# A change to a kernel

A Trainium2 kernel in Tile. Each change is traced through the code before it is run; then its result is given, and at the end why.

## The inputs

From the reference program:

~~~python
D_MODEL = 1024
BATCH = 1
SEQ = 1024
DEPTH = 2
GRID_W = 64
CTX_LEN = 256
EPS = 1e-6
ROPE_THETA = 10000.0
F32 = jnp.float32
A_HEADS = 4
A_QK_DIM = 64
A_V_DIM = 2 * A_QK_DIM
A_WIDTH = A_HEADS * A_V_DIM
A_PROJ = 2 * (A_HEADS * 2 * A_QK_DIM) + A_WIDTH
Q_BLOCK = 128
B_HEADS = 8
B_HEAD = 64
B_WIDTH = B_HEADS * B_HEAD
B_DECAY_LORA = 64
B_AAA_LORA = 64
B_GATE_LORA = 128
B_GN_EPS = 64e-5
B_PROJ = 3 * B_WIDTH + B_DECAY_LORA + B_AAA_LORA + B_GATE_LORA
C_HEADS = 8
C_HEAD = 64
C_WIDTH = C_HEADS * C_HEAD
C_GROUPS = 2
C_REP = C_HEADS // C_GROUPS
C_STATE = 128
C_CONV = 5
C_CHUNK = 128
C_CONV_DIM = C_WIDTH + 2 * C_GROUPS * C_STATE
C_PROJ = C_WIDTH + C_CONV_DIM + 2 * C_HEADS
D_HEADS = 4
D_KEY = 64
D_VAL = 128
D_WIDTH = D_HEADS * D_VAL
D_GATE_LORA = 16
D_GATE_TAU = 16.0
D_CHUNK = 64
D_PROJ = 2 * D_HEADS * D_KEY + 2 * D_WIDTH + D_GATE_LORA
MLP_HIDDEN = 4 * D_MODEL
EVEN_IN = A_PROJ + B_PROJ
ODD_IN = C_PROJ + D_PROJ
MIX_WIDTH = A_WIDTH + B_WIDTH
~~~

The reference program's inputs, by name, type and shape:

~~~text
x: float32 [1, 1024, 1024]
c: float32 [1, 1024]
ctx: float32 [1, 256, 1024]
c_ctx: float32 [1024]
l0_mod_w: float32 [1024, 6144]
l0_mod_b: float32 [6144]
l0_norm1: float32 [1024]
l0_norm2: float32 [1024]
l0_w_in: float32 [1024, 3328]
l0_w_out: float32 [1024, 1024]
l0_mlp_w1: float32 [1024, 4096]
l0_mlp_w2: float32 [4096, 1024]
l0_lam_q1: float32 [64]
l0_lam_k1: float32 [64]
l0_lam_q2: float32 [64]
l0_lam_k2: float32 [64]
l0_subln: float32 [128]
l0_mu: float32 [1792]
l0_w0_f: float32 [512]
l0_w2_f: float32 [64, 512]
l0_w0_b: float32 [512]
l0_w2_b: float32 [64, 512]
l0_a0: float32 [512]
l0_a2: float32 [64, 512]
l0_g2: float32 [128, 512]
l0_k_k: float32 [512]
l0_k_a: float32 [512]
l0_r_k: float32 [512]
l0_lnx_w: float32 [512]
l0_lnx_b: float32 [512]
l1_mod_w: float32 [1024, 6144]
l1_mod_b: float32 [6144]
l1_norm1: float32 [1024]
l1_norm2: float32 [1024]
l1_w_in: float32 [1024, 3104]
l1_w_out: float32 [1024, 1024]
l1_mlp_w1: float32 [1024, 4096]
l1_mlp_w2: float32 [4096, 1024]
l1_conv_w: float32 [5, 1024]
l1_conv_b: float32 [1024]
l1_dt_bias_f: float32 [8]
l1_a_log_f: float32 [8]
l1_dt_bias_b: float32 [8]
l1_a_log_b: float32 [8]
l1_d_skip: float32 [8]
l1_ssm_norm: float32 [512]
l1_gk_up_f: float32 [16, 256]
l1_gk_b_f: float32 [256]
l1_gk_up_b: float32 [16, 256]
l1_gk_b_b: float32 [256]
l1_gla_norm: float32 [128]
final_norm: float32 [1024]
~~~

## The kernel

This version passes the check below. Parts that the changes do not touch are left out, as marked.

~~~python
import math
from contextlib import ExitStack, contextmanager
from itertools import chain, count
import numpy as np
import concourse.bass as bass
import concourse.tile as tile
from concourse import mybir
F32 = mybir.dt.float32
F32R = mybir.dt.float32r
I32 = mybir.dt.int32
AF = mybir.ActivationFunctionType
ALU = mybir.AluOpType
AX = mybir.AxisListType
P = 128
NCTX = 256
NLAT = 1024
NT = NCTX + NLAT
ALL_GROUPS = ((0, 256), (256, 512), (768, 512))
# ... lines 19 to 23 left out
class Net:
    def __init__(self, es, tc, ins):
        self.es, self.tc, self.nc, self.ins = es, tc, tc.nc, ins
        pool = lambda name, bufs=1, **k: es.enter_context(tc.tile_pool(name=name, bufs=bufs, **k))
        self.const = pool("const")
        self.frame(NCTX, NT)
        self.dram = pool("dram", 1, space=DRAM)
        self.nq, self.ps = 0, None
# ... lines 32 to 36 left out
    def last(self, engine):
        return next(i for i in reversed(self.nc.cur_bb.bb.instructions) if i.engine == engine)
    @contextmanager
    def pools(self, **kw):
        with ExitStack() as es:
            for k, b in kw.items():
                setattr(self, k, es.enter_context(self.tc.tile_pool(name=k, bufs=b)))
            yield
    def banks(self, turn, **kw):
        if self.ps:
            self.ps.__exit__(None, None, None)
        self.ps = self.tc.tile_pool(name="ps", bufs=1, space=PSUM)
        self.bank = self.ps.__enter__()
        self.nb, self.turn = kw, turn
# ... lines 51 to 53 left out
        raw = self.wp.tile([P, w], F32, name="wraw", tag="wraw", bufs=self.nw[0])
# ... lines 55 to 59 left out
    def psum(self, n=512, tag=None):
        if tag is None:
            tag = self.turn[self.nq % len(self.turn)]
            self.nq += 1
        return self.bank.tile([P, n], F32, name=tag, tag=tag, bufs=self.nb[tag])
# ... lines 65 to 70 left out
    def split(self, hi, lo, src, eng_hi="v", eng_lo="g"):
        nc = self.nc
        if eng_hi == "a":
            nc.scalar.copy(out=hi, in_=src)
        else:
            nc.vector.tensor_copy(out=hi, in_=src)
        e = nc.gpsimd if eng_lo == "g" else nc.vector
        e.tensor_tensor(out=lo, in0=src, in1=hi.bitcast(F32), op=ALU.subtract)
# ... lines 79 to 92 left out
        for _ in range(iters):
# ... lines 94 to 99 left out
        self.ident = c.tile([P, P], F32, name="ident")
# ... lines 101 to 103 left out
        self.ones = c.tile([P, 1], F32, name="ones")
# ... lines 105 to 109 left out
    def cond(self, c2):
        nc = self.nc
        s = self.const.tile([P, 8, 32], F32, name="silu_c")
        raw = self.const.tile([P, 8, 2], F32, name="c_raw")
# ... lines 114 to 119 left out
        self.silu_c = s
    def mod(self, pool, bufs, modw, modb, which, out):
        nc = self.nc
        for ch in range(4):
            acc = self.psum(256, self.mod_tag)
            for half in range(2):
                for q in range(4):
                    if q % 2 == 0:
                        raw = pool.tile([P, 2, 256], F32, name="mraw", tag="mraw", bufs=bufs)
# ... lines 129 to 131 left out
            row = pool.tile([P, 256], F32, name="modrow", tag="modrow", bufs=1)
# ... lines 133 to 140 left out
    def mods(self, pool, bufs, modw, modb, which, names):
        outs = [self.const.tile([P, 8, 2], F32, name=nm) for nm in names]
        def steps():
            for w, o in zip(which, outs):
                yield from self.mod(pool, bufs, modw, modb, w, o)
        return outs, steps()
    def silu_rows(self, pool, tag):
        nc = self.nc
        rows = pool.tile([P, 2, 1024], F32, name="silu_r")
        for j in range(2):
            for half in range(2):
                ps = self.psum(512, tag)
                for q in range(4):
                    kt = half * 4 + q
                    nc.tensor.matmul(ps[:, q * P : q * P + P], self.silu_c[:, kt, j : j + 1].to_broadcast([P, P]), self.ident,
                                     start=True, stop=True)
                nc.scalar.copy(out=rows[:, j, half * 512 : half * 512 + 512], in_=ps)
        return rows
    def mods_dot(self, pool, rows, bufs, modt, modb, which, names, ctx):
        nc = self.nc
        outs = [self.const.tile([P, 8, 2], F32, name=nm) for nm in names]
        def steps():
            for (t0, w), o, both in zip(which, outs, ctx):
                if not both:
                    nc.gpsimd.memset(o[:, :, 1:2], 0.0)
                for t in range(8):
                    raw = pool.tile([P, 1024], F32, name="mdw", tag="mdw", bufs=bufs)
                    nc.sync.dma_start(out=raw, in_=modt[t0 + t])
                    with self.tc.issue_after(self.last(mybir.EngineType.DVE)):
                        for j in range(1 + both):
                            junk = pool.tile([P, 1024], F32, name="mdj", tag="mdj", bufs=1)
                            nc.vector.tensor_tensor_reduce(out=junk, in0=raw, in1=rows[:, j], scale=1.0, scalar=modb[:, 8 * w + t : 8 * w + t + 1],
# ... lines 173 to 178 stand in the diff
        self.nc.vector.scalar_tensor_tensor(out=out, in0=scale, scalar=1.0, in1=g.unsqueeze(2).to_broadcast([P, 8, 2]),
                                            op0=ALU.add, op1=ALU.mult)
        return out
    def rms_rows(self, pool, xs, g0, gn, eps=1e-6):
        nc = self.nc
        s = slice(g0, g0 + gn)
        nb = gn // P
        tile = lambda nm, bufs: pool.tile([P, 512], F32, name=nm, tag=nm, bufs=bufs)[:, :gn]
        parts = []
        for i, x in enumerate(xs):
            if i < 2:
                sq = tile(f"sq{i}", 1)
                parts.append(sq)
            else:
                sq = tile("lnsq", self.nsq) if self.nsq else tile("adat", self.nadat)
# ... lines 194 to 202 left out
        rs = self.rsqrt_small(pool, ssq, nb, 1.0 / 1024, eps, f"n{nb}")
# ... lines 204 to 244 left out
        for g0, gn in groups:
# ... lines 246 to 255 left out
        for g0, gn in groups:
# ... lines 257 to 260 left out
    def mlp(self, pool, xs, h, w1, w2, gate, groups, aside=iter(()), after=None, wide=None):
        nc = self.nc
        NH = 32
        wide = wide or groups
        hid = {}
        def tile(j):
            w = self.wload(w1[j])
            hh = pool.tile([P, self.nt], F32R, name="hidh", tag="hidh", bufs=3)
            hl = pool.tile([P, self.nt], F32R, name="hidl", tag="hidl", bufs=3)
            def evict(ps, g0, gn):
                r = pool.tile([P, 512], F32, name="relu", tag="relu", bufs=1)[:, :gn]
                nc.scalar.activation(out=r, in_=ps, func=AF.Relu)
                nc.gpsimd.tensor_tensor(out=r, in0=r, in1=r, op=ALU.mult)
                self.split(hh[:, g0 : g0 + gn], hl[:, g0 : g0 + gn], r, eng_lo="v")
            hid[j] = (hh, hl)
            return w, evict
# ... lines 277 to 307 left out
class Rwkv:
# ... lines 309 to 312 left out
        self.kr = [d.tile([10, P, 2, 4, P], F32, name=f"rw_kr{i}") for i in range(2)]
# ... lines 314 to 316 left out
        self.bv = d.tile([4, P, NT], F32, name="rw_bv")
# ... lines 318 to 344 left out
    def pair(self, pool, i, r, kf, v, lora, w2f, w2b, a2, g2):
# ... lines 346 to 351 left out
        for g0, gn in ALL_GROUPS:
# ... lines 353 to 356 left out
        kk = pool.tile([P, NT], F32, name="rw_kk", tag="rw_kk", bufs=1)
        nc.scalar.activation(out=kk, in_=kf, func=AF.Copy, scale=one("k_k"))
        sq = tmp("rw_sq")
        nc.scalar.activation(out=sq, in_=kk, func=AF.Square)
        ss = n.psum(20)
# ... lines 362 to 366 left out
        for g0, gn in ALL_GROUPS:
# ... lines 368 to 380 left out
        bv = tmp("rw_bv")
        for g0, gn in ALL_GROUPS:
# ... lines 383 to 387 left out
        for g0, gn in ALL_GROUPS:
# ... lines 389 to 392 left out
        for d in range(2):
# ... lines 394 to 399 left out
            for b0 in (0, 4, 8):
                nb = min(4, 10 - b0)
# ... lines 402 to 408 left out
        for d, (w2, hw0) in enumerate(((w2f, "hw0f"), (w2b, "hw0b"))):
# ... lines 410 to 423 left out
            E = pool.tile([P, 20, 65], F32, name="rw_E", tag="rw_E", bufs=1)
# ... lines 425 to 429 left out
            for src, e, eng, to in ((kk, E[:, :, 0:64], nc.vector, 0), (kka, Ei, nc.gpsimd, (0, 1)),
# ... lines 431 to 435 left out
                if eng is nc.vector:
                    nc.sync.dma_start(out=self.kr[d][:, :, to, i].rearrange("w p t -> p w t"), in_=t.rearrange("p (w t) -> p w t", t=P))
                    continue
                for rows, slot in zip((slice(0, 64), slice(64, P)), to):
# ... lines 440 to 444 left out
    def natural(d, sw):
        return sw if d == 0 else (1 - sw if sw < 2 else 11 - sw)
    def front(self, sw, o):
# ... lines 448 to 455 stand in the diff
        sc, bt = {}, {}
        o.update(kr=kr, sc=sc, bt=bt)
        for c in range(2):
            for d in range(2):
                tok = slice(c * 64, c * 64 + 64)
                ps = [n.psum(512, "rw") for _ in range(2)]
                for i in range(4):
                    for hh in range(2):
                        rows = slice(64 * hh, 64 * hh + 64)
                        nc.tensor.matmul(ps[hh][:, i * P : i * P + P], bk[d][rows, i, c], kr[d][rows, :, i, tok], start=True, stop=True)
# ... lines 466 to 472 stand in the diff
                    sc[d, c].append(s)
                yield
# ... lines 475 to 481 stand in the diff
        sav = [[T([P, 2, 256], f"sav{hh}", 4) for hh in range(2)] for c in range(2)]
        for c in range(2):
            for hh, rows in enumerate((slice(64, P), slice(0, 64))):
                for d in range(2):
# ... lines 486 to 497 stand in the diff
                sa, sb = o["sc"][d, c]
                for i in range(4):
                    cc = slice(i * 64, i * 64 + 64)
# ... lines 501 to 513 stand in the diff
        for j in range(NB):
            nc.vector.stream_shuffle(out=mr[:, :, j:NB, j], in_=mc[:, :, j:NB], mask=[b + j for b in range(0, 32, NB) for _ in range(NB)])
            if j % 2:
                yield
        uc = T([P, NU, NB], "iuc")
        nc.gpsimd.tensor_copy(out=uc, in_=k["eye8"].unsqueeze(1).to_broadcast([P, NU, NB]))
        pr = T([P, NU, NB], "ipr")
        for t in range(1, NB):
            nc.vector.tensor_tensor(out=pr[:, :, 0 : t + 1], in0=uc[:, :, 0 : t + 1], in1=mr[:, :, t, 0 : t + 1], op=ALU.mult)
# ... lines 523 to 529 stand in the diff
    def inverse(self, o):
        n, nc, k, pool = self.n, self.nc, self.k, self.pool
        NU = 16
        T = lambda shape, nm, bufs=2: pool.tile(shape, F32, name=nm, tag=nm, bufs=bufs)
        of = lambda q: o["sc"][q // 8, q // 4 % 2]
        v = o["v"]
        units = lambda ps: ps.rearrange("p (i t) -> p i t", i=NU)
# ... lines 537 to 543 stand in the diff
                for hh, b, r in quads:
                    nc.tensor.matmul(ps[r, q * 32 : q * 32 + 32], of(q)[hh][r, q % 4, 32 * b : 32 * b + 32], tt[r, q], start=True, stop=True)
            nc.scalar.activation(out=wt, in_=units(ps), func=AF.Copy, scale=-1.0)
            yield
            ps = n.psum(512, "rw")
            for q in range(NU):
                for hh, b, r in quads:
                    nc.tensor.matmul(ps[r, q * 32 : q * 32 + 32], wt[r, q], v[r, q], start=True, stop=True)
            mask = odd(k[f"o{half}"].bitcast(I32).unsqueeze(1)).to_broadcast([P, NU, 16 // half, half])
            nc.vector.copy_predicated(out=odd(v), data=odd(units(ps)), mask=mask)
# ... lines 554 to 560 stand in the diff
            nc.gpsimd.tensor_copy(out=u[r, :, 32:64], in_=v[r])
        ps = n.psum(512, "rw")
# ... lines 563 to 580 stand in the diff
                nc.vector.tensor_copy(out=u[up[hh], :, 32:64], in_=src)
            else:
                nc.scalar.copy(out=u[up[hh], :, 32:64], in_=src)
        o["u"] = u
    def step(self, sw, c, o):
# ... lines 586 to 665 stand in the diff
        ps = n.psum(512, tag)
        nc.tensor.matmul(ps, k["headmean"], flat(yc), start=True, stop=True)
        nc.vector.tensor_tensor(out=flat(yc), in0=flat(yc), in1=ps, op=ALU.subtract)
        nc.scalar.activation(out=t, in_=yc, func=AF.Square)
        yield
        yield
        ss = n.psum(8, tag)
        for i in range(4):
            nc.tensor.matmul(ss[:, 2 * i : 2 * i + 2], t[:, i], k["head2"], start=True, stop=True)
        inv = n.rsqrt_small(pool, ss, 8, 1.0 / 64, 64e-5, f"gn{d}")
# ... lines 676 to 678 left out
        ps = n.psum(512, tag)
        for i in range(4):
            for hh in range(2):
                nc.tensor.matmul(ps[64 * hh : 64 * hh + 64, i * P : i * P + P], inv[:, 2 * i + hh : 2 * i + hh + 1].to_broadcast([P, 64]),
                                 n.ident, start=True, stop=True)
        nc.vector.tensor_tensor(out=flat(yc), in0=flat(yc), in1=ps, op=ALU.mult)
        for i in range(4):
# ... lines 686 to 692 stand in the diff
    def loaded(self, pool, src):
        t = pool.tile([P, 4, P], F32, name="po_l", tag="po_l", bufs=PL)
# ... lines 695 to 701 stand in the diff
        d = net.dram
        mk = lambda nm: [[d.tile([P, NT], F32, name=f"at_{nm}{h}{s}") for s in "hl"] for h in range(4)]
        self.q, self.kk = mk("q"), mk("k")
        self.v = [d.tile([P, 10, P], F32, name=f"at_v{h}") for h in range(4)]
        self.o = d.tile([4, 2, P, NT], F32, name="at_o")
    def project(self, pool, h, W, rope, i):
        self.qk(pool, W(i), h, self.q[i], 0.125, rope)
        self.qk(pool, W(4 + i), h, self.kk[i], 1.0, rope)
# ... lines 710 to 724 left out
    def store(self, pool, t, dst, g0, gn):
        n, nc = self.n, self.nc
        hi = pool.tile([P, 512], F32R, name="at_hi", tag="at_hi", bufs=2)[:, :gn]
        lo = pool.tile([P, 512], F32R, name="at_lo", tag="at_lo", bufs=1)[:, :gn]
# ... lines 729 to 743 left out
    def lam(self, pool, lamv):
# ... lines 745 to 748 left out
        ps = n.psum(2)
        for m in range(2):
            nc.tensor.matmul(ps[:, m : m + 1], pr[:, m : m + 1].to_broadcast([P, P]), n.ones, start=True, stop=True)
        e = pool.tile([P, 2], F32, name="lam_e")
        nc.scalar.activation(out=e, in_=ps, func=AF.Exp)
        nl = pool.tile([P, 1], F32, name="lam_n")
# ... lines 755 to 868 stand in the diff
        rs = n.rsqrt_small(self.pool, ms, 10, 1.0 / 128, 1e-5, "at")
# ... lines 870 to 886 stand in the diff
        self.n, self.nc, self.k = net, net.nc, k
        d = net.dram
# ... lines 889 to 891 left out
        self.bt = d.tile([10, P, 256], F32, name="ss_bt")
        self.cf = d.tile([8, P, 2, P], F32, name="ss_cf")
        self.z = d.tile([4, P, NLAT], F32, name="ss_z")
        self.seen = set()
# ... lines 896 to 916 left out
    def by_token(self, pool, f, dst):
        n, nc = self.n, self.nc
        for b0 in range(0, 10, 4):
            nb = min(4, 10 - b0)
# ... lines 921 to 952 left out
        ps = n.psum(320, "sp")
# ... lines 954 to 957 left out
        nc.scalar.copy(out=self.dt, in_=ps.rearrange("p (w c) -> p w c", c=32)[:, :, 0:16])
# ... lines 959 to 961 left out
        ps = n.psum(480, "sp")
        for s, nm in enumerate(("upto", "from", "all")):
# ... lines 964 to 966 left out
        nc.scalar.copy(out=tot, in_=psv[:, 2])
# ... lines 968 to 975 left out
    def scan(self, pool, ypool):
        n, nc = self.n, self.nc
        self.pool = pool
        T = self.tile
# ... lines 980 to 1011 left out
    def tile(self, shape, nm, bufs=1):
        return self.pool.tile(shape, F32, name=nm, tag=nm, bufs=bufs)
    def intra(self, w):
        n, nc, k, T = self.n, self.nc, self.k, self.tile
# ... lines 1016 to 1040 left out
                nc.tensor.matmul(pd, k["after" if d == 0 else "before"], rl.rearrange("p h t -> p (h t)"), start=d == 0, stop=d == 1)
# ... lines 1042 to 1046 left out
        py = n.psum(512, "mm")
        for hd in range(8):
# ... lines 1049 to 1061 left out
        n, nc, k, T = self.n, self.nc, self.k, self.tile
# ... lines 1063 to 1065 left out
        pe, py = n.psum(512, "sp"), n.psum(512, "mm")
# ... lines 1067 to 1077 left out
    def post(self, w, o):
        n, nc, k, T = self.n, self.nc, self.k, self.tile
        t0 = w * P
        x, z, y = T([P, 4, P], f"su0{w % 2}"), T([P, 4, P], f"su1{w % 2}"), self.y[w]
        nc.sync.dma_start(out=x, in_=self.xf[w])
        nc.sync.dma_start(out=z, in_=self.z[:, :, t0 : t0 + P].rearrange("j p t -> p j t"))
        for j in range(4):
            nc.vector.scalar_tensor_tensor(out=y[:, j], in0=x[:, j], scalar=k["d_skip"][:, j : j + 1], in1=y[:, j], op0=ALU.mult, op1=ALU.add)
        nc.gpsimd.tensor_tensor(out=y, in0=y, in1=z, op=ALU.mult)
        nc.scalar.activation(out=x, in_=y, func=AF.Square)
        ss = n.psum(2, "si")
        for j in range(4):
            nc.tensor.matmul(ss[:, j // 2 : j // 2 + 1], x[:, j], n.ones, start=j % 2 == 0, stop=j % 2 == 1)
        rs = n.rsqrt_small(self.pool, ss, 2, 1.0 / 256, 1e-6, "ss")
        bc = n.psum(256, "si")
        for g in range(2):
            nc.tensor.matmul(bc[:, g * P : g * P + P], rs[:, g : g + 1].to_broadcast([P, P]), n.ident, start=True, stop=True)
        for j in range(4):
            nc.vector.scalar_tensor_tensor(out=y[:, j], in0=y[:, j], scalar=k["ssm_norm"][:, j : j + 1], in1=bc[:, j // 2 * P : j // 2 * P + P],
                                           op0=ALU.mult, op1=ALU.mult)
        n.split(o[0][:, :, t0 : t0 + P], o[1][:, :, t0 : t0 + P], y, "a")
LEVELS = (32, 16, 8, 4, 2, 1)
class Gla:
# ... lines 1101 to 1119 left out
    def values(self, pool, w, h, j):
        n, nc = self.n, self.nc
        def evict(ps, g0, gn):
            t = pool.tile([P, 512], F32, name="zg", tag="zg", bufs=3)[:, :gn]
            nc.scalar.copy(out=t, in_=ps)
            vt = pool.tile([P, 4, P], F32, name="gf_vt", tag="gf_vt", bufs=2)[:, : gn // P]
            ps = n.psum(gn, "ss")
            for b in range(gn // P):
                nc.tensor.transpose(ps[:, b * P : b * P + P], t[:, b * P : b * P + P], n.ident)
            nc.scalar.copy(out=vt, in_=ps.rearrange("p (w f) -> p w f", f=P))
            nc.sync.dma_start(out=self.vt[g0 : g0 + gn, j, :].rearrange("(w p) f -> p w f", p=P), in_=vt)
        n.proj(w, h, ALL_GROUPS, evict)
# ... lines 1132 to 1140 left out
        self.L = {}
# ... lines 1142 to 1234 left out
    def scan(self, pool, keep):
        n, nc = self.n, self.nc
        T = lambda shape, nm, bufs=1: pool.tile(shape, F32, name=nm, tag=nm, bufs=bufs)
# ... lines 1238 to 1244 left out
        R = (slice(0, 64), slice(64, 128))
# ... lines 1246 to 1284 left out
    def post(self, pool, o):
        n, nc, k = self.n, self.nc, self.k
        for h in range(4):
            for s in (slice(0, 512), slice(512, 1024)):
                g = pool.tile([P, 512], F32, name="gp_g", tag="gp_g", bufs=2)
                sq = pool.tile([P, 512], F32, name="gp_sq", tag="gp_sq", bufs=1)
                nc.sync.dma_start(out=g, in_=self.g[h][:, s])
                y = self.y[h][:, s]
                nc.scalar.activation(out=sq, in_=y, func=AF.Square)
                ss = n.psum(4, "si")
                for b in range(4):
                    nc.tensor.matmul(ss[:, b : b + 1], sq[:, b * P : b * P + P], n.ones, start=True, stop=True)
                rs = n.rsqrt_small(pool, ss, 4, 1.0 / 128, 1e-6, "gl")
                bc = n.psum(512, "si")
                for b in range(4):
                    nc.tensor.matmul(bc[:, b * P : b * P + P], rs[:, b : b + 1].to_broadcast([P, P]), n.ident, start=True, stop=True)
                nc.vector.scalar_tensor_tensor(out=y, in0=y, scalar=k["gla_norm"], in1=bc, op0=ALU.mult, op1=ALU.mult)
                nc.vector.tensor_tensor(out=y, in0=y, in1=g, op=ALU.mult)
                n.split(o[h][0][:, s], o[h][1][:, s], y, "a")
                yield
# ... lines 1305 to 1316 left out
NB=8
# ... lines 1318 to 1361 left out
def pack_inputs(inp):
# ... lines 1363 to 1406 left out
    ms = masks(), masks1()
    for l, m in enumerate(ms):
        A[f"cols{l}"], off[f"cols{l}"] = pack(cols[l])
# ... lines 1410 to 1419 stand in the diff
        nc = n.nc
        dma = nc.sync.dma_start
        n.consts(I["ident"], I["sel"])
        k0, k1 = {}, {}
        def packed(pool, k, nm):
            t = pool.tile([P, I[nm].shape[1]], F32, name="t_" + nm)
            dma(out=t, in_=I[nm])
            k.update({s: t[:, a:b] for s, (a, b) in off[nm].items()})
        packed(n.const, k0, "cols0")
        packed(n.const, k1, "cols1")
        n.cond(I["c2"])
        x1 = n.dram.tile([8, P, NLAT], F32, name="x1")
        L = lambda name: tc.tile_pool(name=name, bufs=1)
        R = lambda name: tc.tile_pool(name=name, bufs=1, side="right")
# ... lines 1434 to 1442 left out
        def finish(steps):
            for _ in steps:
                pass
        def mix_steps(xs, w, k0, o, gate, groups, ms=range(8), tags=None):
# ... lines 1447 to 1468 left out
        nc.vector.tensor_scalar(out=k0["subln8"], in0=k0["subln"], scalar1=1.0 - (0.8 - 0.6 * math.exp(0.0)), scalar2=None, op0=ALU.mult)
        rw, at = Rwkv(n, k0), Attn(n, k0)
        mods0 = lambda pool, bufs, which, *names: n.mods(pool, bufs, I["modw0"], k0["mod_b"], which, names)
        with n.pools(wp=1, act=16):
# ... lines 1473 to 1483 left out
            with R("prep") as pp:
                lo = pp.tile([P, 1536], F32, name="lora")
# ... lines 1486 to 1488 left out
                dma(out=rope, in_=I["rope"].rearrange("p (a t) -> p a t", a=2))
                lw = lo[0:64, 0:512], lo[0:64, 512:1024], lo[:, 0:512], lo[:, 1024:1536]
                wdad = rw.shifted(pp, W(24), h, 12, "f_lo")
                gd = rw.shifted(pp, W(25), h, 13, "f_v")
                lr = rw.lora(pp, wdad, gd)
                for i in range(4):
                    kf = rw.shifted(pp, W(16 + i), h, 4 + i, "f_k")
                    r = rw.shifted(pp, W(12 + i), h, i, "f_r")
                    v = rw.shifted(pp, W(20 + i), h, 8 + i, "f_v")
# ... lines 1498 to 1517 stand in the diff
        n.nw = (2, 3)
        n.nadat, n.nsq, n.pool_adds = 2, NSQ, True
        xres = ExitStack()
        xp = xres.enter_context(R("xp"))
        npool = xres.enter_context(R("np"))
        with R("o") as op:
            def loaded(src, i, cuts=(0, NT)):
                t = op.tile([P, 2, NT], F32R, name="o", tag="o", bufs=4)
                for a, b in zip(cuts, cuts[1:]):
                    dma(out=t[:, :, a:b].bitcast(F32), in_=src[i][:, :, a:b].rearrange("s p t -> p s t"))
                return t[:, 0], t[:, 1]
            os = [loaded(rw.o, i, CUTS) for i in range(4)]
# ... lines 1530 to 1532 left out
            os = [loaded(at.o, i) for i in range(4)]
# ... lines 1534 to 1553 left out
        for g0, gn in LAT_GROUPS:
# ... lines 1555 to 1583 left out
        with R("glt") as pp, L("feat") as fp:
            aside = chain(gl.scores(pp, ap), gl.decayed(pp, keep), gl.scan(gls, keep))
# ... lines 1586 to 1655 left out
    I = {k: nc.dram_tensor(f"in_{k}_dram", v.shape, _mybir.dt.float32, kind="ExternalInput").ap() for k, v in arrays.items()}
# ... lines 1657 to 1662 left out
~~~

## The check

Each version is built for the chip and then run in the instruction-level simulator with its race detector on. The run must end, and the outputs must be finite and agree with the reference within bounds. A version can fail by a data race, a semaphore race, a deadlock, NaN or inf, wrong values, a read of memory that it has not written, or a refusal by the build. The simulator fills memory that was never written with NaN and refuses most reads of bytes that still belong to an earlier tile. Tile gives a tile its slot at its first write; tiles of one tag take their slots in the order in which the code first writes them, while other ready work may be reordered; a deadlock over slots is found when the kernel is built. The race detector takes semaphore waits and drains, with what follows from them, as order. Queue order serves between TensorE's matmuls and transposes, except in the row-tile case below; on another engine it does not order a compute instruction's write after an earlier compute instruction's read, whatever the distance. It also counts as data races, when nothing orders them, two engines on one PSUM bank and 32-partition quadrant, reads included; two matmuls from different row tiles of one tiling mode into one bank and quadrant; and two Pool instructions in which different Q7 cores both read or both write the same 16 partitions, the cores being counted from each operand's start partition. A wait on an engine's compute instruction covers its earlier compute instructions. Most reads of SBUF or PSUM bytes last written under another tensor's name are refused, padding included.

## Change 1, to the kernel above

~~~diff
--- before.py
+++ after.py
@@ -173,6 +173,29 @@
                                                            op0=ALU.mult, op1=ALU.add, accum_out=o[:, t, j : j + 1])
                     if t % 2:
                         yield
+        return outs, steps()
+    def mods_mul(self, pool, tag, bufs, modt, modb, which, names):
+        nc, E = self.nc, mybir.EngineType
+        outs = [self.const.tile([P, 8, 2], F32, name=nm) for nm in names]
+        def steps():
+            for j in range(2):
+                row = pool.tile([P, 1024], F32, name="silu_r", tag="silu_r", bufs=1)
+                for half in range(2):
+                    ps = self.psum(512, tag)
+                    for q in range(4):
+                        nc.tensor.matmul(ps[:, q * P : q * P + P], self.silu_c[:, half * 4 + q, j : j + 1].to_broadcast([P, P]), self.ident,
+                                         start=True, stop=True)
+                    nc.scalar.copy(out=row[:, half * 512 : half * 512 + 512], in_=ps)
+                for (t0, w), o in zip(which, outs):
+                    for t in range(8):
+                        raw = pool.tile([P, 1024], F32, name="mdw", tag="mdw", bufs=bufs)
+                        nc.sync.dma_start(out=raw, in_=modt[t0 + t])
+                        with self.tc.issue_after(self.last(E.Pool)), self.tc.issue_after(self.last(E.Activation)):
+                            nc.gpsimd.tensor_tensor(out=raw, in0=raw, in1=row, op=ALU.mult)
+                            nc.scalar.activation(out=raw, in_=raw, func=AF.Copy, accum_out=o[:, t, j : j + 1])
+                        yield
+            for (t0, w), o in zip(which, outs):
+                nc.gpsimd.tensor_tensor(out=o, in0=o, in1=modb[:, 8 * w : 8 * w + 8].unsqueeze(2).to_broadcast([P, 8, 2]), op=ALU.add)
         return outs, steps()
     def mod_gain(self, g, scale, name):
         out = self.const.tile([P, 8, 2], F32, name=name)
@@ -448,8 +471,8 @@
         n, nc, k, pool = self.n, self.nc, self.k, self.pool
         T = lambda shape, nm, bufs=1: pool.tile(shape, F32, name=nm, tag=nm, bufs=bufs)
         bk = [T([P, 4, 2, P], "rbk", 3) for d in range(2)]
-        mb = T([P, 2, 2, 4, 64], "imb", 2)
-        kr = [T([P, 2, 4, P], "rkr", 6) for d in range(2)]
+        mb = T([P, 2, 2, 4, 64], "imb", 1)
+        kr = [T([P, 2, 4, P], "rkr", 4) for d in range(2)]
         for d in range(2):
             nc.sync.dma_start(out=kr[d], in_=self.kr[d][sw])
             nc.sync.dma_start(out=bk[d], in_=self.bk[d][:, :, 2 * sw : 2 * sw + 2].rearrange("p i c s t -> p i c (s t)"))
@@ -466,7 +489,7 @@
                 sc[d, c] = []
                 for hh in range(2):
                     rows = slice(64 * hh, 64 * hh + 64)
-                    s = T([P, 4, P], f"rs{hh}", 10)
+                    s = T([P, 4, P], f"rs{hh}", 6)
                     nc.vector.tensor_tensor(out=s, in0=ps[hh].rearrange("p (i t) -> p i t", i=4),
                                             in1=k["scmask"].unsqueeze(1).to_broadcast([P, 4, P]), op=ALU.mult)
                     nc.gpsimd.tensor_tensor(out=mb[rows, d, c], in0=s[rows, :, 0:64], in1=k["d8"][rows].unsqueeze(1).to_broadcast([64, 4, 64]), op=ALU.mult)
@@ -475,7 +498,7 @@
                 ps = n.psum(512, "rw")
                 for i in range(4):
                     nc.tensor.transpose(ps[:, i * P : i * P + P], bk[d][:, i, c], n.ident)
-                bt[d, c] = T([P, 4, P], "rbt", 10)
+                bt[d, c] = T([P, 4, P], "rbt", 6)
                 nc.scalar.copy(out=bt[d, c], in_=ps.rearrange("p (i f) -> p i f", i=4))
                 yield
         yield from self.blocks(mb.rearrange("p d c i t -> p (d c i) t"), o)
@@ -486,12 +509,9 @@
                     src = self.vt[d][sw * P + c * 64 : sw * P + c * 64 + 64, hh].rearrange("t i f -> t (i f)")
                     nc.sync.dma_start(out=sav[c][hh][rows, d], in_=src)
         o["sav"] = sav
-    def back(self, o):
-        yield from self.values(o)
-        yield from self.inverse(o)
     def values(self, o):
         n, nc = self.n, self.nc
-        o["bv"] = self.pool.tile([P, 2, 512], F32, name="rbv", tag="rbv", bufs=2)
+        o["bv"] = []
         for c in range(2):
             ps = n.psum(512, "rw")
             for d in range(2):
@@ -501,13 +521,14 @@
                     oc = slice(d * 256 + i * 64, d * 256 + i * 64 + 64)
                     nc.tensor.matmul(ps[0:64, oc], sa[64:128, i, 0:64], o["sav"][c][0][64:128, d, cc], start=True, stop=True)
                     nc.tensor.matmul(ps[64:128, oc], sb[0:64, i, 0:64], o["sav"][c][1][0:64, d, cc], start=True, stop=True)
-            nc.scalar.copy(out=o["bv"][:, c], in_=ps)
+            o["bv"].append(self.pool.tile([P, 512], F32, name="rbv", tag="rbv", bufs=3))
+            nc.scalar.copy(out=o["bv"][c], in_=ps)
             yield
     def blocks(self, mb, o):
         n, nc, k, pool = self.n, self.nc, self.k, self.pool
         NU = 16
         T = lambda shape, nm, bufs=2: pool.tile(shape, F32, name=nm, tag=nm, bufs=bufs)
-        mc = T([P, NU, NB], "imc")
+        mc = T([P, NU, NB], "imc", 1)
         nc.vector.tensor_reduce(out=mc, in_=mb.rearrange("p u (b t) -> p u t b", t=NB), op=ALU.add, axis=AX.X)
         nc.gpsimd.tensor_tensor(out=mc, in0=mc, in1=k["neg8"].unsqueeze(1).to_broadcast([P, NU, NB]), op=ALU.add)
         mr = T([P, NU, NB, NB], "imr", 1)
@@ -523,7 +544,7 @@
             nc.vector.tensor_reduce(out=uc[:, :, t], in_=pr[:, :, 0 : t + 1], op=ALU.add, axis=AX.X, negate=True)
             yield
         nb = 32 // NB
-        v = T([P, NU, 32], "id", 2)
+        v = T([P, NU, 32], "id", 1)
         nc.gpsimd.tensor_tensor(out=v.rearrange("p u (b t) -> p u b t", t=NB), in0=uc.unsqueeze(2).to_broadcast([P, NU, nb, NB]),
                                 in1=k["blk8"].rearrange("p (b t) -> p b t", t=NB).unsqueeze(1).to_broadcast([P, NU, nb, NB]), op=ALU.mult)
         o["v"] = v
@@ -537,7 +558,7 @@
         quads = [(hh, b, slice(64 * hh + 32 * b, 64 * hh + 32 * b + 32)) for b in range(2) for hh in range(2)]
         for half in (8, 16)[NB // 16 :]:
             odd = lambda t: t.rearrange("p u (b h t) -> p u b h t", h=2, t=half)[:, :, :, 1]
-            tt, wt = T([P, NU, 32], "itt"), T([P, NU, 32], "iwt")
+            tt, wt = T([P, NU, 32], "itt", 1), T([P, NU, 32], "iwt", 1)
             nc.vector.transpose(out=tt, in_=v)
             ps = n.psum(512, "rw")
             for q in range(NU):
@@ -554,7 +575,7 @@
             yield
         up, dn = [slice(0, 32), slice(64, 96)], [slice(32, 64), slice(96, 128)]
         u = T([P, NU, 64], "iu", 2)
-        tt, wt = T([P, NU, 32], "itt"), T([P, NU, 32], "iwt")
+        tt, wt = T([P, NU, 32], "itt", 1), T([P, NU, 32], "iwt", 1)
         nc.vector.transpose(out=tt, in_=v)
         nc.gpsimd.tensor_scalar(out=u[:, :, 0:32], in0=v, scalar1=k["top"][:, 0:1], scalar2=1.0, op0=ALU.mult, op1=ALU.mult)
         for r in dn:
@@ -563,18 +584,17 @@
         for q in range(NU):
             for hh in range(2):
                 nc.tensor.matmul(ps[dn[hh], q * 32 : q * 32 + 32], of(q)[hh][up[hh], q % 4, 32:64], tt[up[hh], q], start=True, stop=True)
-        yield
         for hh in range(2):
             src = units(ps[dn[hh]])
             if hh:
                 nc.vector.tensor_scalar(out=wt[dn[hh]], in0=src, scalar1=-1.0, scalar2=None, op0=ALU.mult)
             else:
                 nc.scalar.activation(out=wt[dn[hh]], in_=src, func=AF.Copy, scale=-1.0)
+        yield
         ps = n.psum(512, "rw")
         for q in range(NU):
             for hh in range(2):
                 nc.tensor.matmul(ps[up[hh], q * 32 : q * 32 + 32], wt[dn[hh], q], v[dn[hh], q], start=True, stop=True)
-        yield
         for hh in range(2):
             src = units(ps[up[hh]])
             if hh:
@@ -586,80 +606,92 @@
         n, nc, pool = self.n, self.nc, self.pool
         A, B = slice(0, 64), slice(64, 128)
         last = sw == 9 and c == 1
-        tag = "ry" if sw == 9 else "rw"
         tok = slice(c * 64, c * 64 + 64)
         units = [(d, i, hh, rows) for d in range(2) for i in range(4) for hh, rows in enumerate((A, B))]
         part = lambda t, d, i: t[:, (4 * d + i) * 64 : (4 * d + i) * 64 + 64]
         kr, sav, S = o["kr"], o["sav"][c], self.S
-        ps = n.psum(512, tag)
+        ps = n.psum(512, "rw")
         for d, i, hh, rows in units:
             nc.tensor.matmul(part(ps, d, i)[rows], kr[d][rows, 0, i, tok], S[rows, d, i], start=True, stop=True)
+        pm = pool.tile([P, 512], F32, name="rpm", tag="rpm", bufs=2)
+        nc.vector.tensor_tensor(out=pm, in0=o["bv"][c], in1=ps, op=ALU.add)
         yield
-        pm = pool.tile([P, 512], F32, name="rpm", tag="rpm", bufs=2)
-        nc.vector.tensor_tensor(out=pm, in0=o["bv"][:, c], in1=ps, op=ALU.add)
-        ps = n.psum(512, tag)
+        ps = n.psum(512, "rw")
         for d, i, hh, rows in units:
             nc.tensor.matmul(part(ps, d, i)[rows], o["u"][rows, 8 * d + 4 * c + i], part(pm, d, i)[rows], start=True, stop=True)
-        yield
         flat = lambda t: t.rearrange("p d f -> p (d f)")
         nc.scalar.activation(out=flat(sav[0][A]), in_=ps[A], func=AF.Copy, scale=-1.0)
         nc.vector.tensor_scalar(out=flat(sav[1][B]), in0=ps[B], scalar1=-1.0, scalar2=None, op0=ALU.mult)
+        yield
         cc = lambda i: slice(i * 64, i * 64 + 64)
         if not last:
-            ps = n.psum(512, tag)
+            ps = n.psum(512, "rw")
             for d, i, hh, rows in units:
                 nc.tensor.matmul(part(ps, d, i)[rows], o["bt"][d, c][:, i, 64 * hh : 64 * hh + 64], sav[hh][:, d, cc(i)], start=True, stop=True)
-            yield
             Sn = pool.tile([P, 2, 4, 64], F32, name="S", tag="S", bufs=2)
             s8 = lambda t: t.rearrange("p d i t -> p (d i) t")
             nc.vector.tensor_tensor(out=s8(Sn), in0=s8(S), in1=ps.rearrange("p (u t) -> p u t", u=8), op=ALU.add)
             nc.vector.tensor_tensor(out=s8(Sn), in0=s8(Sn), in1=self.end[:, 2 * sw + c, :].unsqueeze(2).to_broadcast([P, 8, 64]), op=ALU.mult)
             self.S = Sn
-        ps = n.psum(512, tag)
+        yield
+        ps = n.psum(512, "rw")
         for q, (d, i, hh, rows) in enumerate(units):
             nc.tensor.matmul(part(ps, d, i)[rows], S[rows, d, i], kr[d][rows, 1, i, tok], start=q < 2, stop=False)
         for q, (d, i, hh, rows) in enumerate(units):
             nc.tensor.matmul(part(ps, d, i)[rows], sav[hh][:, d, cc(i)], o["sc"][d, c][hh][:, i, 64:P], start=False, stop=q >= 14)
         if c == 0:
             o["y"] = self.out.tile([P, 2, 4, P], F32, name="ryt", tag="ryt", bufs=2)
-        yield
         nc.scalar.copy(out=o["y"][:, :, :, tok].rearrange("p d i t -> p (d i) t"), in_=ps.rearrange("p (u t) -> p u t", u=8))
-        yield
         if c == 1:
             for d in range(2):
                 w, y = self.natural(d, sw), o["y"][:, d]
                 if w in self.half:
-                    self.posts.append(self.post(self.out, w, d, y, "rz" if sw < 9 else "mm"))
+                    self.written += 1
+                    self.posts.append(self.post(self.out, w, d, y, "mm"))
                 else:
                     self.half.add(w)
                     nc.sync.dma_start(out=self.yd[w], in_=y)
+        yield
     def window(self, sw, o):
         for c in range(2):
             yield from self.step(sw, c, o)
-    def scan(self, pool, aside):
+    def prep(self, sw, o):
+        yield from self.front(sw, o)
+        yield from self.values(o)
+        yield from self.inverse(o)
+    def output(self):
+        while self.posts or self.written < 10:
+            if self.posts:
+                yield from self.posts.pop(0)
+            yield
+    def scan(self, pool, asides):
         self.pool = pool
-        self.half, self.posts = set(), []
-        os = [{} for _ in range(12)]
-        for g in (self.front(0, os[0]), self.back(os[0]), self.front(1, os[1])):
-            for _ in g:
-                pass
+        self.half, self.posts, self.written = set(), [], 0
+        os = [{} for _ in range(11)]
+        for _ in self.prep(0, os[0]):
+            pass
         self.start(pool)
+        output, q = self.output(), 0
         for sw in range(10):
-            turn = [self.window(sw, os[sw])] + [self.back(os[sw + 1])] * (sw < 9) + [self.front(sw + 2, os[sw + 2])] * (sw < 8) + self.posts
-            self.posts = []
-            for q in count():
+            turn = [self.window(sw, os[sw])] + [self.prep(sw + 1, os[sw + 1])] * (sw < 9)
+            while turn:
                 turn = [g for g in turn if next(g, 0) is None]
-                if not turn:
-                    break
-                if q % 8 == 4:
-                    next(aside, None)
+                next(output, None)
+                q += 1
+                for every, steps in asides:
+                    if q % every == 0:
+                        next(steps, None)
+            os[sw].clear()
+        turn = [output] + [steps for _, steps in asides]
+        while turn:
+            turn = [g for g in turn if next(g, 0) is None]
     def post(self, pool, w, d, y, tag):
         n, nc, k = self.n, self.nc, self.k
         s = slice(w * P, w * P + P)
         load = lambda src: self.loaded(pool, src)
         flat = lambda t: t.rearrange("p i t -> p (i t)")
         t, bv, g = load(self.yd[w]), load(self.bv[:, :, s].rearrange("i p t -> p i t")), load(self.g[:, :, s].rearrange("i p t -> p i t"))
-        yc = pool.tile([P, 4, P], F32, name="po_y", tag="po_y", bufs=PY)
+        yc = pool.tile([P, 4, P], F32, name="po_y", tag="po_y", bufs=1)
         way = lambda x, back: x[:, :, ::-1] if back else x
         nc.gpsimd.tensor_tensor(out=yc, in0=way(y, d == 1), in1=way(t, d == 0), op=ALU.add)
         yield
@@ -686,7 +718,7 @@
             nc.scalar.activation(out=yc[:, i], in_=yc[:, i], func=AF.Identity, scale=k["lnx_w"][:, i : i + 1], bias=k["lnx_b"][:, i : i + 1])
         nc.gpsimd.tensor_tensor(out=yc, in0=yc, in1=bv, op=ALU.add)
         nc.gpsimd.tensor_tensor(out=yc, in0=yc, in1=g, op=ALU.mult)
-        hi, lo = (pool.tile([P, 4, P], F32R, name=nm, tag=nm, bufs=2) for nm in ("po_hi", "po_lo"))
+        hi, lo = (pool.tile([P, 4, P], F32R, name=nm, tag=nm, bufs=1) for nm in ("po_hi", "po_lo"))
         n.split(hi, lo, yc)
         for part, t in enumerate((hi, lo)):
             nc.sync.dma_start(out=self.o[:, part, :, s].rearrange("i p t -> p i t"), in_=t.bitcast(F32))
@@ -695,7 +727,6 @@
         self.nc.sync.dma_start(out=t, in_=src)
         return t
 SWAP16 = list(range(16, 32)) + list(range(16))
-E_BUFS = 4
 class Attn:
     def __init__(self, net, k):
         self.n, self.nc, self.k = net, net.nc, k
@@ -755,114 +786,107 @@
         nc.vector.tensor_tensor(out=nl, in0=e[:, 1:2], in1=e[:, 0:1], op=ALU.subtract)
         nc.vector.tensor_scalar(out=nl, in0=nl, scalar1=-(0.8 - 0.6 * math.exp(0.0)), scalar2=None, op0=ALU.add)
         self.nlam = nl
-    def heads(self, pool, others):
+    def heads(self, pool):
         self.pool = pool
         ahead, norm = iter(()), iter(())
         for hd in range(4):
-            for qp in range(5):
-                if qp == 0:
-                    kv = self.load(hd)
-                o = self.queries(hd, qp)
-                for b in range(2):
-                    for m in range(2):
-                        self.scores(o, kv[0], b, m)
-                        yield
-                        for _ in range(2 if b + m else 0):
-                            if next(ahead, 0) is None:
-                                yield
-                        next(norm, None)
-                        others = [g for g in others if next(g, 0) is None]
-                    self.differ(o, b)
+            yield from ahead
+            ahead = iter(())
+            K, v = self.load(hd)
+            for qb in range(10):
+                o = self.queries(hd, qb)
+                for m in range(2):
+                    self.scores(o, K, m)
+                    yield
+                    next(ahead, None)
+                    next(ahead, None)
+                    next(norm, None)
+                self.differ(o, qb)
                 yield from ahead
-                ahead = self.mix(hd, qp, kv[1], o)
-                if qp == 0:
+                ahead = self.mix(qb, v, o)
+                if qb == 1:
                     yield from norm
                     if hd:
-                        norm = self.norm(hd - 1, *self.whole)
+                        norm = self.norm(hd - 1, *whole)
+            whole = self.oT, self.rz
         yield from ahead
-        yield from self.norm(3, *self.whole)
+        yield from self.norm(3, *whole)
     def tile(self, nm, dt=F32R, w=NT, bufs=1):
         return self.pool.tile([P, w], dt, name=nm, tag=nm, bufs=bufs)
     def load(self, hd):
         n, nc, tl = self.n, self.nc, self.tile
         K = []
         for m in range(2):
-            k = tl(f"ak{m}", bufs=2)
+            k = tl(f"ak{m}")
             for half in range(2):
                 nc.sync.dma_start(out=k[64 * half : 64 * half + 64].bitcast(F32), in_=self.kk[hd][half][64 * m : 64 * m + 64])
             K.append(k)
-        v = tl("av", F32, bufs=2).rearrange("p (w f) -> p w f", f=P)
+        v = tl("av", F32).rearrange("p (w f) -> p w f", f=P)
         nc.sync.dma_start(out=v, in_=self.v[hd])
         self.rz = self.pool.tile([P, 10], F32, name="a_rz", tag="a_rz", bufs=2)
+        self.oT = tl("a_o", F32, bufs=2)
         return K, v
-    def queries(self, hd, qp):
+    def queries(self, hd, qb):
         nc, tl = self.nc, self.tile
-        tiny = lambda nm: self.pool.tile([P, 2, 2], F32, name=nm, tag=nm, bufs=2)
-        QS = []
+        tiny = lambda nm: self.pool.tile([P, 2], F32, name=nm, tag=nm, bufs=2)
+        QS, s = [], slice(qb * P, qb * P + P)
         for m in range(2):
-            qh, ql = tl(f"aqh{m}", F32R, 256, 2), tl(f"aql{m}", F32R, 256, 2)
-            for half in range(2):
-                nc.sync.dma_start(out=qh[64 * half : 64 * half + 64].bitcast(F32),
-                                  in_=self.q[hd][0][64 * m : 64 * m + 64, qp * 256 : qp * 256 + 256])
-                nc.sync.dma_start(out=ql[64 * half : 64 * half + 64].bitcast(F32),
-                                  in_=self.q[hd][1][64 * m : 64 * m + 64, qp * 256 : qp * 256 + 256])
-            QS.append((qh, ql))
-        return dict(q=QS, nk=256 if qp == 0 else NT, mx=tiny("a_mx"), z=tiny("a_z"), r=tiny("a_r"), e={}, rz=self.rz, part=slice(2 * qp, 2 * qp + 2))
-    def scores(self, o, K, b, m):
+            qs = [tl(f"aq{m}{x}", F32R, P, 2) for x in "hl"]
+            for part, t in enumerate(qs):
+                for half in range(2):
+                    nc.sync.dma_start(out=t[64 * half : 64 * half + 64].bitcast(F32), in_=self.q[hd][part][64 * m : 64 * m + 64, s])
+            QS.append(qs)
+        return dict(q=QS, nk=256 if qb < 2 else NT, mx=tiny("a_mx"), z=tiny("a_z"), r=tiny("a_r"), e={}, rz=self.rz, oT=self.oT)
+    def scores(self, o, K, m):
         n, nc = self.n, self.nc
-        q, nk = slice(b * P, b * P + P), o["nk"]
-        e = o["e"][b, m] = self.tile(f"a_e{m}", F32, bufs=E_BUFS)
-        ps = n.psum(1536, f"at{m}")
+        nk = o["nk"]
+        e = o["e"][m] = self.tile(f"a_e{m}", F32, bufs=3 - 2 * m)
+        ps = n.psum(1536, "at")
         qh, ql = o["q"][m]
         for k0 in range(0, nk, 512):
             s = slice(k0, min(k0 + 512, nk))
-            nc.tensor.matmul(ps[:, s], qh[:, q], K[m][:, s], start=True, stop=False)
-            nc.tensor.matmul(ps[:, s], ql[:, q], K[m][:, s], start=False, stop=True)
-        mx = o["mx"][:, b, m : m + 1]
+            nc.tensor.matmul(ps[:, s], qh, K[m][:, s], start=True, stop=False)
+            nc.tensor.matmul(ps[:, s], ql, K[m][:, s], start=False, stop=True)
+        mx = o["mx"][:, m : m + 1]
         nc.vector.tensor_reduce(out=mx, in_=ps[:, :nk], op=ALU.max, axis=AX.X, negate=True)
-        nc.scalar.activation(out=e[:, :nk], in_=ps[:, :nk], func=AF.Exp, bias=mx, accum_out=o["z"][:, b, m : m + 1])
-    def differ(self, o, b):
+        nc.scalar.activation(out=e[:, :nk], in_=ps[:, :nk], func=AF.Exp, bias=mx, accum_out=o["z"][:, m : m + 1])
+    def differ(self, o, qb):
         nc = self.nc
-        z, r, nk = o["z"][:, b], o["r"][:, b], o["nk"]
+        z, r, nk = o["z"], o["r"], o["nk"]
         nc.vector.reciprocal(out=r, in_=z)
-        nc.gpsimd.tensor_copy(out=o["rz"][:, o["part"].start + b : o["part"].start + b + 1], in_=r[:, 0:1])
+        nc.gpsimd.tensor_copy(out=o["rz"][:, qb : qb + 1], in_=r[:, 0:1])
         f = self.pool.tile([P, 1], F32, name="a_f", tag="a_f", bufs=4)
         nc.vector.scalar_tensor_tensor(out=f, in0=r[:, 1:2], scalar=self.nlam, in1=z[:, 0:1], op0=ALU.mult, op1=ALU.mult)
-        e0, e1 = o["e"][b, 0][:, :nk], o["e"][b, 1][:, :nk]
+        e0, e1 = o["e"][0][:, :nk], o["e"][1][:, :nk]
         nc.vector.scalar_tensor_tensor(out=e0, in0=e1, scalar=f, in1=e0, op0=ALU.mult, op1=ALU.add)
-    def mix(self, hd, qp, v, o):
+    def mix(self, qb, v, o):
         n, nc, tl = self.n, self.nc, self.tile
-        es, nb = o["e"], o["nk"] // 256
-        if qp == 0:
-            self.oT = tl("a_o", F32, bufs=2)
-        oT, rz = self.oT, o["rz"]
-        po = n.psum(256, "po")
+        e, nb, oT = o["e"][0], o["nk"] // P, o["oT"]
+        po = n.psum(512, "po")[:, :P]
         ws = []
-        for k2 in range(nb + 1):
-            if k2 < nb:
+        for k0 in range(0, nb + 4, 4):
+            if k0 < nb:
+                w = min(4, nb - k0)
                 ps = n.psum(512, "mm")
-                for kk in range(2):
-                    c = slice(k2 * 256 + kk * P, k2 * 256 + kk * P + P)
-                    for b in range(2):
-                        nc.tensor.transpose(ps[:, kk * 256 + b * P : kk * 256 + b * P + P], es[b, 0][:, c], n.ident)
-                ws.append(tl("a_w", F32, 512, 3))
-                nc.scalar.copy(out=ws[k2], in_=ps)
-            for kk in range(2 if k2 else 0):
-                kb = 2 * k2 - 2 + kk
-                nc.tensor.matmul(po, v[:, kb], ws[k2 - 1][:, kk * 256 : kk * 256 + 256], start=kb == 0, stop=kb == 2 * nb - 1)
-            yield
-        nc.scalar.copy(out=oT[:, qp * 256 : qp * 256 + 256], in_=po)
-        if qp == 4:
-            self.whole = oT, rz
+                for kk in range(w):
+                    nc.tensor.transpose(ps[:, kk * P : kk * P + P], e[:, (k0 + kk) * P : (k0 + kk) * P + P], n.ident)
+                ws.append(tl("a_w", F32, 512, 2))
+                nc.scalar.copy(out=ws[-1][:, : w * P], in_=ps[:, : w * P])
+            if k0:
+                for kb in range(k0 - 4, min(k0, nb)):
+                    nc.tensor.matmul(po, v[:, kb], ws[k0 // 4 - 1][:, kb % 4 * P : kb % 4 * P + P], start=kb == 0, stop=kb == nb - 1)
+            if k0 < nb:
+                yield
+        nc.scalar.copy(out=oT[:, qb * P : qb * P + P], in_=po)
     def norm(self, hd, oT, rz):
         n, nc, tl = self.n, self.nc, self.tile
-        sq = tl("a_oh", F32)
-        nc.scalar.activation(out=sq, in_=oT, func=AF.Square)
-        yield
-        yield
-        ss = n.psum(10, "mm")
-        for b in range(10):
-            nc.tensor.matmul(ss[:, b : b + 1], sq[:, b * P : b * P + P], n.ones, start=True, stop=True)
+        ss = n.psum(512, "mm")[:, :10]
+        for g0, gn in ALL_GROUPS:
+            sq = tl("a_oh", F32, 512, 2)
+            nc.scalar.activation(out=sq[:, :gn], in_=oT[:, g0 : g0 + gn], func=AF.Square)
+            for b in range(gn // P):
+                c = g0 // P + b
+                nc.tensor.matmul(ss[:, c : c + 1], sq[:, b * P : b * P + P], n.ones, start=True, stop=True)
         ms = self.pool.tile([P, 10], F32, name="a_ms", tag="a_ms", bufs=1)
         nc.vector.tensor_tensor(out=ms, in0=rz, in1=rz, op=ALU.mult)
         nc.vector.tensor_tensor(out=ms, in0=ms, in1=ss, op=ALU.mult)
@@ -870,17 +894,16 @@
         nc.vector.tensor_tensor(out=rs, in0=rs, in1=rz, op=ALU.mult)
         for g0, gn in ALL_GROUPS:
             yield
-            yield
-            ps = n.psum(gn, "mm")
+            ps = n.psum(512, "mm")
             for b in range(gn // P):
                 c = g0 // P + b
                 nc.tensor.matmul(ps[:, b * P : b * P + P], rs[:, c : c + 1].to_broadcast([P, P]), n.ident, start=True, stop=True)
             s = slice(g0, g0 + gn)
-            nc.vector.scalar_tensor_tensor(out=oT[:, s], in0=oT[:, s], scalar=self.k["subln8"], in1=ps, op0=ALU.mult, op1=ALU.mult)
-        oh, ol = tl("a_oh"), tl("a_ol")
-        n.split(oh, ol, oT)
-        nc.sync.dma_start(out=self.o[hd, 0], in_=oh.bitcast(F32))
-        nc.sync.dma_start(out=self.o[hd, 1], in_=ol.bitcast(F32))
+            nc.vector.scalar_tensor_tensor(out=oT[:, s], in0=oT[:, s], scalar=self.k["subln8"], in1=ps[:, :gn], op0=ALU.mult, op1=ALU.mult)
+            oh, ol = tl("a_oh", F32R, 512, 2)[:, :gn], tl("a_ol", F32R, 512)[:, :gn]
+            n.split(oh, ol, oT[:, s])
+            nc.sync.dma_start(out=self.o[hd, 0][:, s], in_=oh.bitcast(F32))
+            nc.sync.dma_start(out=self.o[hd, 1][:, s], in_=ol.bitcast(F32))
 CH = P
 class Ssd:
     def __init__(self, net, k):
@@ -1410,10 +1433,9 @@
         A[f"masks{l}"], off[f"masks{l}"] = pack(m)
     return {k: np.ascontiguousarray(v, dtype=F) for k, v in A.items()}, off
 CUTS = (0, 256, 384, 1152, 1280)
-PL = 6
+PL = 3
 NSQ = 1
 MRAW = 12
-PY = 2
 def network(tc, I, off, out):
     with ExitStack() as es:
         n = Net(es, tc, I)
@@ -1498,20 +1520,12 @@
                     rw.pair(pp, i, r, kf, v, lr, *lw)
                     at.project(pp, h, W, rope, i)
             at.lam(n.const, k0["lamv"])
-        heads = L("at")
-        n.banks(("rw",), rw=5, rz=2, ry=1)
-        post = L("post")
-        rw.out = post.__enter__()
-        with R("scan") as sp, n.pools(mo=1):
-            (g1, sh2, sc2, g2), mods = n.mods_dot(n.mo, n.silu_rows(n.mo, "rz"), 2, I["modt0"], k0["mod_b"],
-                                                  [(8 * q, 2 + q) for q in range(4)], ("g1", "sh2", "sc2", "g2"), (True,) * 4)
-            rw.scan(sp, mods)
-            finish(mods)
+        n.banks(("rw",), at=1, mm=1, po=1, rw=3)
+        with L("at") as ap, L("post") as rw.out, R("scan") as sp, n.pools(mo=1):
+            (g1, sh2, sc2, g2), mods = n.mods_mul(n.mo, "mm", 2, I["modt0"], k0["mod_b"], [(8 * q, 2 + q) for q in range(4)], ("g1", "sh2", "sc2", "g2"))
+            heads = at.heads(ap)
+            rw.scan(sp, ((3, heads), (4, mods)))
             gain2 = n.mod_gain(k0["norm2"], sc2, "gain2")
-        n.banks(("mm",), at0=1, at1=1, mm=1, po=1)
-        finish(at.heads(heads.__enter__(), rw.posts))
-        heads.__exit__(None, None, None)
-        post.__exit__(None, None, None)
         m0.__exit__(None, None, None)
         usual()
         n.wp = es.enter_context(R("wp"))
~~~

### Trace

1. The diff, hunk by hunk:
   - `mods_mul` is new. It uses tags `silu_r` (1) and `mdw`, PSUM tag "mm", Pool multiply, ScalarE `accum_out`, and a Pool bias add.
   - `front`: `imb` 2→1, `rkr` 6→4, `rs0`/`rs1` 10→6, `rbt` 10→6.
   - `values`: one `rbv` tile per chunk, 3 slots.
   - `blocks`/`inverse`: `imc`, `id`, `itt`, `iwt` go to 1; yields move.
   - `step`: all PSUM is tag "rw"; yields move.
   - `scan`: `prep`, `output`, `asides`, `written`.
   - `post`: `po_y`, `po_hi`, `po_lo` at 1, `PL` 3, tag "mm".
   - `Attn`: 128-query blocks, K/V at 1, `a_e0` 3, `a_e1` 1, `a_w` 2, `at` PSUM 1536 wide, split `norm`.
   - `network`: banks `at=1, mm=1, po=1, rw=3`; pools at, post, scan and mo are open together.

2. PSUM size. `n.psum(1536, "at")` is 6144 bytes, or 3 banks. With mm 1, po 1 and rw 3 the total is 8 banks. The Trainium skill's PSUM page gives 8 banks of 2 KiB per partition, so it fits exactly. The score slices 0:512, 512:1024 and 1024:1280 each stay in one bank.

3. SBUF, in bytes.
   - scan: rbk 12288, imb 4096, rkr 16384, rs 24576, rbt 12288, sav 16384, rbv 6144, imc 512, imr 4096, iuc+ipr 2048, id+itt+iwt 6144, iu 8192, rpm 4096, S 4096. Sum 121344.
   - post: 8192+6144+2048+4096 = 20480.
   - mo: 4096+8192 = 12288.
   - at: ak 10240, av 5120, a_o 10240, aq 4096, a_e 20480, a_w 4096, a_oh 4096, a_ol 2048. Sum 60416.
   - Total 214528, above the nominal 212992 that 208 KiB gives.

4. That disagreement needs the passing version's sum. Its scan pool is 121344 plus 4096 (imb), 8192 (rkr), 16384 (rs), 8192 (rbt), 2048 (rbv), 512, 2048 and 4096, giving 166912. Its post is 32768 and its mo is 8192+8192+4096 = 20480. That totals 220160, which builds, so the builder's limit is at least that. The new total is 5632 bytes lower. The new small tiles (`a_rz`, `a_mx`, `a_z`, `a_r`, `a_f`, `a_ms`, the `rsqrt_small` scratch) are about twenty tiles of 8 to 40 bytes, under 5632 even at 128 bytes each. Space closes.

5. Slot deadlock. Slots of one tag are taken in code order, so if every first write in code order finds a slot whose accesses are all earlier in code, the earliest unfinished instruction can always run. One round advances `window(sw)` and `prep(sw+1)` by one yield each.
   - Round 1: `rkr` needs 2 new beside 2 live, 4 slots. `rbk` needs 2, and the old ones were last read by the transposes in `prep(sw)`. `imb` was last read by `blocks(sw)`, which is finished.
   - Rounds 1 and 3 take `rs` copies 5 and 6. Round 5 needs copy 7, the slot of `sc[0,0]` of sw. Its last reader is the output matmul of step c=0, which is round 4, and the window runs first in a round. Round 7 needs `sc[1,0]`, also freed in round 4.
   - `rbt`: rounds 2 and 4 take 5 and 6; round 6 needs `bt[0,0]`, last read in the state stage, round 3. Closed with three rounds to spare.

6. Single-slot `id`, `itt`, `iwt`: does a window still read `v`? `step` reads `o["u"]`, `o["bt"]`, `o["sc"]` and `o["bv"]`, never `o["v"]`. `iu` has 2 slots for sw and sw+1. Within `inverse`, each new `tt` is first written after the matmuls of the former one. `rbv`: `append` precedes `o["bv"][c]`, so c=0 and c=1 index entries 0 and 1; two are live against 3 slots.

7. `S`: `Sn` takes the second slot while the old `S` serves the output matmuls. The next `Sn` comes after those. For `last`, no `Sn` is made and the output reads the local `S`.

8. Does `ryt` (2) block because posts lag? Posts arise at sw=1 (w=1, 0) and sw=6 to 9 (two each), so `written` reaches 10. A post touches `y` before its first yield, and its visible yields are few. `prep` gives 8 + 4 + 7 + 2 + 5 rounds, about 26. The two posts of sw=7 start in that window or in sw=8, while y of sw=9 is first written in round 4 of window 9. Even sw=6 is clear before sw=8. The final loop drains `output`, whose condition ends once `posts` is empty and `written` is 10. Posts now run one at a time, so `po_l` 3, `po_y` 1 and `po_hi`/`po_lo` 1 suffice. Lines 676 to 678 are left out.

9. Tag "mm" has one slot and four users. Could one hold it over a yield?
   - `mix` copies `ps` to `ws` before its yield.
   - `norm` consumes `ss` in `ms` before the loop's first yield, and each later `ps` before the next.
   - `mods_mul` copies each half at once.
   - `post` subtracts or multiplies before another `psum`.
   No one holds it. `po` does span yields, but `yield from ahead` drains one `mix` before the next, and its bank is private, so no `start=True` clears its bits.

10. `mix` by hand. For nb=2, k0=0 transposes w=2 and copies 256 columns; k0=4 multiplies kb 0, 1. For nb=10, k0=0, 4, 8, 12: `ws[2]` is first written at k0=8, after `ws[0]` was read at k0=4, so 2 slots do. The last trip reads kb 8, 9 from `ws[2]`, columns 0:256, which were written. `start` falls at kb=0 and `stop` at kb=9.

11. Heads. K and V have one slot; `yield from ahead` precedes `load`, so block 9's mix has read `v`. `a_e0` holds qb and qb+1 of 3; `a_e1` is freed by `differ`. `norm(hd-1)` starts after qb=1 and gets 16 or more `next` calls for 3 yields, so `a_o` and `a_rz` slots free before head hd+1. All ten columns of `rz` and of `oT` are written by then. The row scale is carried: `ms = rz*rz*ss`, then `rs*rz`.

12. `mods_mul` values. The row matmul gives `silu_c` along the free axis on each partition. ScalarE sums `raw*row` into `o[:, t, j]` for all t and j, and the bias `modb[:, 8*w : 8*w+8]` comes last, the same sum as `mods_dot`. The Pool operands are all SBUF, with no PSUM, so they are legal. Both `issue_after` edges point to earlier instructions, so no cycle arises. The final loop exhausts `mods` before `mod_gain` reads `sc2`.

13. PSUM row tiles. In `step`, rows A write partitions 0-63 and rows B write 64-127, separate quadrants. In `inverse`, `up` writes `dn` in distinct quadrants. The attention and mods matmuls use all 128 rows. Moving a yield moves no operand.

14. Weighing. No printed line yields a fault. The riskiest new access is the `rs` slot reuse in round 5, closed by the output matmuls of round 4; next is SBUF space, closed by the larger passing total. The remaining doubt is small tiles and left-out lines. The forecast is a pass.

Verdict before the run: it passes the check (chance of passing: 85 in 100).

### Result

The version passed the check. It also gave the right result on a Trainium2 chip.

## Why change 1 passed

A near version produced NaN or inf:

~~~text
NonfiniteError: rw_o_109 has 32768 nan elements, 100%
~~~

From that version to this one:

~~~diff
--- before.py
+++ after.py
@@ -647,4 +647,5 @@
                 w, y = self.natural(d, sw), o["y"][:, d]
                 if w in self.half:
+                    self.written += 1
                     self.posts.append(self.post(self.out, w, d, y, "mm"))
                 else:
@@ -660,5 +661,5 @@
         yield from self.inverse(o)
     def output(self):
-        while True:
+        while self.posts or self.written < 10:
             if self.posts:
                 yield from self.posts.pop(0)
@@ -666,5 +667,5 @@
     def scan(self, pool, asides):
         self.pool = pool
-        self.half, self.posts = set(), []
+        self.half, self.posts, self.written = set(), [], 0
         os = [{} for _ in range(11)]
         for _ in self.prep(0, os[0]):
@@ -676,5 +677,5 @@
             while turn:
                 turn = [g for g in turn if next(g, 0) is None]
-                next(output)
+                next(output, None)
                 q += 1
                 for every, steps in asides:
@@ -682,7 +683,7 @@
                         next(steps, None)
             os[sw].clear()
-        while self.posts:
-            next(output)
-        next(output)
+        turn = [output] + [steps for _, steps in asides]
+        while turn:
+            turn = [g for g in turn if next(g, 0) is None]
     def post(self, pool, w, d, y, tag):
         n, nc, k = self.n, self.nc, self.k
@@ -1525,6 +1526,4 @@
             heads = at.heads(ap)
             rw.scan(sp, ((3, heads), (4, mods)))
-            finish(heads)
-            finish(mods)
             gain2 = n.mod_gain(k0["norm2"], sc2, "gain2")
         m0.__exit__(None, None, None)
~~~

The easiest place to break is the tail of `scan`. The last `window` appends the posts of w=9 and w=2, and `output` runs posts one at a time.

In the near version `while self.posts: next(output)` stops as soon as the last post is popped. That call takes it to its first yield, and the single `next(output)` after it to its second, ahead of the `head2` matmuls. Its stores to `self.o` are never issued. Left unfinished is w=2, columns 256 to 384.

The later load follows `CUTS`; for 256:384 it moves 128 × 2 × 128 = 32768 elements, the number in `rw_o_109 has 32768 nan elements, 100%`. w=9's cut has the same size, but w=9 is popped first and runs to its end before w=2 is popped, so among the cuts only the one of w=2 fits the message.

Here `while turn` calls `output` until it is exhausted. `while self.posts or self.written < 10` lets it end only after all ten posts are appended and the last `yield from` has finished. The count fits: two posts at sw=1, two at each of sw=6 to 9. The rule is in the code: an empty list does not mean the popped generator is done. That never-written memory is filled with NaN comes from the stated check.

The trace in hindsight. The forecast was right. Step 8 decided it: "The final loop drains `output`, whose condition ends once `posts` is empty and `written` is 10", with ten posts recounted correctly. Step 14 ranked the `rs` slot reuse as riskiest instead, though the near version broke at the drain. The recounts hold: 214528 and 220160 bytes, 8 banks, 26 rounds of `prep`, 16 calls of `norm`. One detail of step 4 is off: it gives the small tiles as 8 to 40 bytes, but `a_f` is `[P, 1]` in F32, 4 bytes, which does not change its bound. Step 4 compares with the passing total and estimates the small tiles; the run settles that the space suffices. Step 8 leans on lines 676 to 678, left out, for the yields of `post`, and the run settles `ryt` as well.

To carry over. When a change puts generators behind a queue that pops each before running it, check that the final drain runs until the driving generator is exhausted, not until the queue is empty, and that every item has been appended before it may end.
